# A change to a kernel

A Trainium2 kernel in raw Bass. Each change is traced through the code before it is run; then its result is given, and at the end why.

## The inputs

From the reference program:

~~~python
D_MODEL = 1024
BATCH = 1
SEQ = 1024
DEPTH = 1
DEC_BATCH = 8
DEC_SEQ = 1
PAST_LEN = 2048
PAGE_SIZE = 128
HEAD_DIM = 64
MIX_WIDTH = D_MODEL
N_HEADS_A = MIX_WIDTH // 2 // HEAD_DIM
N_HEADS_B = MIX_WIDTH // 2 // HEAD_DIM
N_KV_B = N_HEADS_B // 4
GQA_GROUP = N_HEADS_B // N_KV_B
A_PATTERNS = ((128, 1), (512, 4), (2048, 16))
A_WINDOW_MAX = 2048
B_WINDOW = 128
BLK = 128
D_FF = 2816
NUM_BUCKETS = 32
MAX_DISTANCE = 2048
N_HEADS_TOTAL = N_HEADS_A + N_HEADS_B
ALPHA = (2 * DEPTH) ** 0.25
BETA = (8 * DEPTH) ** -0.25
LN_EPS = 1e-5
NEG = -1e30
SCALE = HEAD_DIM ** -0.5
PROJ_COLS = 3 * N_HEADS_A * HEAD_DIM + N_HEADS_B * HEAD_DIM + 2 * N_KV_B * HEAD_DIM
kernel_name = "hymba_dilated_swa_sink_macaron_deepnorm_step"
~~~

The reference program's inputs, by name, type and shape:

~~~text
x_prompt: float32 [1, 1024, 1024]
x_sample: float32 [8, 1, 1024]
cache_a_k: float32 [1, 8, 2048, 8, 64]
cache_a_v: float32 [1, 8, 2048, 8, 64]
cache_b_k: float32 [1, 8, 128, 2, 64]
cache_b_v: float32 [1, 8, 128, 2, 64]
c_prompt: float32 [1, 1024]
c_sample: float32 [8, 1024]
rel_bias: float32 [32, 16]
w_ada: float32 [1, 1024, 9216]
b_ada: float32 [1, 9216]
ffn1_wg: float32 [1, 1024, 2816]
ffn1_wu: float32 [1, 1024, 2816]
ffn1_wd: float32 [1, 2816, 1024]
w_in: float32 [1, 1024, 2304]
w_out: float32 [1, 1024, 1024]
sinks: float32 [1, 8]
ffn2_wg: float32 [1, 1024, 2816]
ffn2_wu: float32 [1, 1024, 2816]
ffn2_wd: float32 [1, 2816, 1024]
ln_g: float32 [1, 3, 1024]
ln_b: float32 [1, 3, 1024]
~~~

## The kernel

This version passes the check below. Parts that the changes do not touch are left out, as marked.

~~~python
import math
from contextlib import ExitStack
import numpy as np
import concourse.bass as bass
from concourse import mybir
P = 128
D = 1024
KT = D // P
TP = 1024
NS = 8
T = TP + NS
TB = TP // P
NG = 3
TG = T // NG
PG = TG - NS
FF = 2816
FT = FF // P
CH = FT // 2
HD = 64
# ... lines 20 to 23 left out
MT = MODS * KT
NC1 = 1 + NS
ALPHA = 2.0 ** 0.25
EPS = 1e-5
NEG = -1e30
UNIT_D = NG * KT
# ... lines 30 to 33 left out
AXX = mybir.AxisListType.X
class Arena:
    def __init__(self, nc):
        self.nc, self.base = nc, (nc.sbuf_base + 31) // 32 * 32
    def at(self, name, shape, dtype, offset):
        size = 4 * int(np.prod(shape[1:]))
        assert offset % 32 == 0 and self.base + offset + size <= self.nc.sbuf_usable_end, (name, offset, size)
        return self.nc.alloc_sbuf_tensor_at(name, shape, dtype, offset=self.base + offset)
def up32(n):
    return (n + 31) // 32 * 32
class Numbers:
    def __init__(self, steps):
        self.of = {s: n + 1 for n, s in enumerate(steps)}
        self.total = len(self.of)
    def __getitem__(self, step):
        return self.of[step]
# ... lines 50 to 64 left out
    for kind, step in enumerate(STEPS_OF):
# ... lines 66 to 71 left out
    rows = np.arange(NS * NH)
# ... lines 73 to 75 left out
def build(nc, io):
    ctx = ExitStack()
    with ctx:
        arena = Arena(nc)
        def sem(name):
            return ctx.enter_context(nc.semaphore(name))
# ... lines 82 to 84 left out
        Y = arena.at("Y", [P, KT, T], F32, off); off += 4 * KT * T
        HOFF = off
        Hhi = arena.at("Hhi", [P, KT, T], F32R, off); off += 4 * KT * T
        Hlo = arena.at("Hlo", [P, KT, T], F32R, off); off += 4 * KT * T
# ... lines 89 to 101 left out
        meanw = arena.at("meanw", [P, P], F32, off); off += 4 * P
# ... lines 103 to 106 left out
        A9 = arena.at("A9", [P, KT, NC1], F32, off); off += 4 * KT * NC1
        B9 = arena.at("B9", [P, KT, NC1], F32, off); off += 4 * KT * NC1
        G9 = arena.at("G9", [P, KT, NC1], F32, off); off += 4 * KT * NC1
        yS = arena.at("yS", [P, KT, NS], F32, off); off += 4 * KT * NS
        yv = arena.at("yv", [P, 2, KT], F32, off); off += 4 * 2 * KT
        epst = arena.at("epst", [P, 8], F32, off); off += 32
# ... lines 113 to 129 left out
        o = LNOFF
# ... lines 131 to 140 stand in the diff
        CROW = arena.at("CROW", [NC1 * KT, P], F32, HOFF + 4 * TB * D + 4 * D + 4 * P)
        OUTT = [arena.at(f"OUTT{i}", [P, D], F32, HOFF + 4 * D * i) for i in range(4)]
        OUTS = arena.at("OUTS", [NS, D], F32, HOFF + 16 * D)
        psum = ctx.enter_context(nc.psum_tensor("psum", [P, 8, 512], F32))
        bank = [psum[:, i, :] for i in range(8)]
        MISC = 7
        def group(g):
            return slice(g * TG, (g + 1) * TG)
# ... lines 149 to 159 left out
        class Stream:
            def __init__(self, name):
                self.hi, self.ready = sem(name + "_w_hi"), sem(name + "_w_ready")
        class FFN:
            def __init__(self, n):
                self.n = n
                self.w = Stream(f"ffn{n}")
                self.up_done, self.down_done = sem(f"ffn{n}_up_done"), sem(f"ffn{n}_down_done")
                self.silu_done, self.gf_done = sem(f"ffn{n}_silu_done"), sem(f"ffn{n}_gf_done")
                self.g_hi, self.g_ready = sem(f"ffn{n}_g_hi"), sem(f"ffn{n}_g_ready")
                self.y_evac = sem(f"ffn{n}_y_evac")
                names = [f"ffn{n}_wg", f"ffn{n}_wu", f"ffn{n}_wd"]
                g, u, d = (io[x][0] for x in names)
                self.wg, self.wu = (x.rearrange("(k p) n -> p k n", p=P) for x in (g, u))
                self.wd = d
# ... lines 175 to 179 left out
        ffn = {1: FFN(1), 2: FFN(2)}
# ... lines 181 to 187 left out
                count[i] += PIECES[name] // ring
# ... lines 189 to 217 stand in the diff
            sp.dma_start(RAW[raw][:, :, :], src).then_inc(raw_in[raw], 16)
        def split_hi(act, phase, slot, raw, use):
            act.wait_ge(raw_in[raw], use * 16 + 16 * (RAW_BEFORE[phase][raw] + 1))
            act.activation(Whi[slot][:, :, :], RAW[raw][:, :, :], ACT.Copy).then_inc(W[phase].hi, 1)
# ... lines 222 to 225 left out
        def after_phase(sp, phase):
            i = ORDER.index(phase)
            if i:
                before = ORDER[i - 1]
# ... lines 230 to 234 left out
        def ffn_slot_free(eng, x, c, s):
            if s < 4:
                eng.wait_ge(x.up_done, 6 * c + 3 * (s // 2 + 1))
            else:
                eng.wait_ge(x.down_done, UNIT_D * c + UNIT_D)
        def ffn_split_hi(act, x, c, s):
            ffn_slot_free(act, x, c, s)
# ... lines 242 to 249 stand in the diff
                    gate, up = bank[2 * (u % 2)], bank[2 * (u % 2) + 1]
# ... lines 251 to 257 stand in the diff
                            last = mm3(pe, bk[:, 0:TG], Whi[s][:, k, :], Wlo[s][:, k, :],
                                       Hhi[:, k, group(g)], Hlo[:, k, group(g)], k == 0, k == KT - 1)
                    last.then_inc(x.up_done, 1)
            if ada is not None:
                ada_pe(pe, ada)
            pe.wait_ge(x.w.ready, 6 * c + 3 + 6)
            for g in range(NG):
                pe.wait_ge(x.g_ready, 6 * c + g + 6)
                for d in range(KT):
                    v = KT * g + d
                    bk = bank[4 + v % 3]
                    pe.wait_ge(x.y_evac, UNIT_D * c + v + 1)
                    for j in range(2):
                        last = mm3(pe, bk[:, 0:TG], Whi[4 + j][:, d, :], Wlo[4 + j][:, d, :],
                                   Ghi[j][:, group(g)], Glo[j][:, group(g)], j == 0, j == 1)
# ... lines 273 to 278 stand in the diff
                act.wait_ge(x.gf_done, 6 * c + u + 1)
                act.activation(SIL[u % 2][:, :], bank[2 * (u % 2)][:, 0:TG], ACT.Silu).then_inc(x.silu_done, 1)
                act.wait_ge(x.down_done, UNIT_D * c + KT * (u % 3 + 1))
                act.wait_ge(x.gf_done, 6 * c + u + 3)
                act.activation(Ghi[u // 3][:, group(u % 3)], GF[u % 2][:, :], ACT.Copy).then_inc(x.g_hi, 1)
                if more and u == 2:
                    for s in (0, 1):
                        ffn_split_hi(act, x, c + 1, s)
# ... lines 287 to 300 stand in the diff
                    bk = bank[4 + v % 3]
                    n = TG if g < NG - 1 else PG
                    cols = slice(g * TG, g * TG + n)
                    dve.wait_ge(x.down_done, UNIT_D * c + v + UNIT_D + 1)
                    last = dve.scalar_tensor_tensor(Y[:, d, cols], bk[:, 0:n], G9[:, d, 0:1], Y[:, d, cols],
                                                    ALU.mult, ALU.add)
                    if g == NG - 1:
                        last = dve.tensor_tensor(yS[:, d, :], yS[:, d, :], bk[:, PG:TG], ALU.add)
# ... lines 309 to 314 stand in the diff
                pool.wait_ge(x.g_hi, 6 * c + u + 1)
                pool.tensor_tensor(Glo[j][:, group(g)], GF[u % 2][:, :], Ghi[j][:, group(g)].bitcast(F32),
                                   ALU.subtract).then_inc(x.g_ready, 1)
# ... lines 318 to 323 left out
        ADA_FIRST = 4
        ADA_ALL = MT // 6
# ... lines 326 to 347 left out
        def ada_turn_dve(dve, m):
            dve.wait_ge(ada_turned, m + 1)
            for j in range(2):
                bias = vecT[:, bass.ds(6 * m + j, 3, step=2)].unsqueeze(2).to_broadcast([P, 3, NC1])
# ... lines 352 to 355 left out
        def mod(i):
# ... lines 357 to 361 left out
        def prep(dve, shift, scale, norm, last_norm=False):
            def step(ins):
                prep_steps[0] += 1
                ins.then_inc(mod_prep, 1)
                dve.wait_ge(mod_prep, prep_steps[0])
            if scale is not None:
# ... lines 368 to 375 stand in the diff
                step(dve.tensor_tensor(B9[:, :, :], A9[:, :, :], b.unsqueeze(2).to_broadcast([P, KT, NC1]), ALU.mult))
                step(dve.tensor_tensor(B9[:, :, :], B9[:, :, :], mod(shift), ALU.add))
# ... lines 378 to 381 left out
        def prep_gate(dve, which, factor):
            for ins in (lambda: dve.tensor_scalar(G9[:, :, :], mod(which), factor, None, ALU.mult),
                        lambda: dve.memset(yS[:, :, :], 0.0)):
                prep_steps[0] += 1
                ins().then_inc(mod_prep, 1)
                dve.wait_ge(mod_prep, prep_steps[0])
        def samples_in(dve):
            for ins in (lambda: dve.tensor_tensor(yS[:, :, :], yS[:, :, :], G9[:, :, 1:], ALU.mult),
                        lambda: dve.tensor_tensor(Y[:, :, TP:], Y[:, :, TP:], yS[:, :, :], ALU.add)):
# ... lines 391 to 443 stand in the diff
                fetch(sp, phase, source(2 * i + j), 2 * i + j, j, i)
        def pair_split_hi(act, phase, done, i, j):
# ... lines 446 to 457 stand in the diff
                        last = mm3(pe, bank[u][:, 0:TG], Whi[j][:, k, :], Wlo[j][:, k, :],
                                   Hhi[:, k, group(g)], Hlo[:, k, group(g)], k == 0, k == KT - 1)
                    last.then_inc(done, 1)
# ... lines 461 to 471 left out
        def wout_source(t):
# ... lines 473 to 480 stand in the diff
                    n = TG if g < NG - 1 else PG
                    d, cols = 2 * i + j, slice(g * TG, g * TG + n)
# ... lines 483 to 499 left out
        AUG = HD + 1
        RW = NH * AUG + NH
        MAXO = NH * AUG
# ... lines 503 to 507 left out
        for i in range(2):
            qS.append(arena.at(f"qS{i}", [P, 4, P], F32, o)); o += 4 * 4 * P
        REC = []
# ... lines 511 to 516 stand in the diff
        SS = [arena.at(f"SS{i}", [P, 4, 2 * P], F32, WOFF + 4096 * i) for i in range(2)]
# ... lines 518 to 526 left out
        MR = arena.at("MR", [P, 3, RW], F32, WOFF + 16384)
# ... lines 528 to 541 left out
        t_done, t_evac, pv_done, o_evac = sem("t_done"), sem("t_evac"), sem("pv_done"), sem("o_evac")
        rec_stored = [sem(f"rec_stored{i}") for i in range(2)]
# ... lines 544 to 547 left out
        class Half:
# ... lines 549 to 553 left out
            def __init__(self, phase, i, l, even=None, half_i=None):
                self.phase, self.i, self.l = phase, i, l
                self.even = i % 2 == 0 if even is None else even
                self.half_i = i // 2 if half_i is None else half_i
            def step(self, n):
                h = self.H[self.phase]
                di, l = (self.l + n) // h, (self.l + n) % h
                i = self.i + di
                if isinstance(i, int) and i >= self.COUNT[self.phase]:
                    if self.phase == "N":
                        return None
                    return Half(self.NEXT[self.phase], 0, 0).step((i - self.COUNT[self.phase]) * h + l)
                if isinstance(i, int) and i < 0:
                    if self.phase == "L":
                        return None
                    b = self.BEFORE[self.phase]
                    return Half(b, self.COUNT[b] - 1, self.H[b] - 1).step(i * h + l + 1)
                if isinstance(i, int):
                    return Half(self.phase, i, l)
                even = self.even == (di % 2 == 0)
                half_i = self.half_i + (di // 2 if self.even else (di + 1) // 2)
                return Half(self.phase, i, l, even, half_i)
# ... lines 576 to 608 left out
            def bias(self, h):
# ... lines 610 to 621 left out
            def record(self):
                if self.phase == "N" and not self.is_b:
# ... lines 624 to 629 stand in the diff
                return 0 if self.even else 1
# ... lines 631 to 647 left out
        def stage_q(pool, hf):
# ... lines 649 to 653 left out
            for t in range(2):
                src = hf.columns(projT[:, tile + t, 0:TP], False)
                if hf.phase != "L":
                    src = src if hf.phase == "M" else src.rearrange("p (r j) -> p r j", r=1)
# ... lines 658 to 678 left out
        def max_dve(dve, hf):
            if hf is None:
                return
# ... lines 682 to 695 stand in the diff
                h = 4 * hf.hh + j
                last = dve.tensor_tensor_reduce(
# ... lines 698 to 704 stand in the diff
                return
# ... lines 706 to 712 stand in the diff
                return
            act.wait_ge(sub_done, hf.x + 1)
            s = SS[hf.parity][:, :, 0:hf.blocks * P]
            act.activation(s, s, ACT.Exp).then_inc(exp_done, 1)
# ... lines 717 to 725 left out
        def turn_act(act, hf):
# ... lines 727 to 729 left out
            src = psum[:, 4:6, :].rearrange("p a (j k q) -> p (a j) k q", j=2, k=2)[:, :, 0:nb, :]
# ... lines 731 to 741 left out
            last.then_inc(pv_done, 1)
# ... lines 743 to 751 stand in the diff
# ... lines 752 to 759 left out
            def step(ins):
                n[0] += 1
                ins.then_inc(merge_step, 1)
                dve.wait_ge(merge_step, merge_at(b, "b", n[0]))
# ... lines 764 to 772 left out
        def merge_a_dve(dve, hf):
            b = hf.i
            outs = MR[:, :, 0:MAXO].rearrange("p s (h a) -> p s h a", a=AUG)
            maxima = MR[:, :, MAXO:MAXO + NH]
            n = [0]
            def step(ins):
                n[0] += 1
                ins.then_inc(merge_step, 1)
                dve.wait_ge(merge_step, merge_at(b, "a", n[0]))
# ... lines 782 to 832 left out
        def attn_act(act, hf):
# ... lines 834 to 848 stand in the diff
        LAST = Half("N", TB - 1, 3)
        def attn_sp(sp, hf):
# ... lines 851 to 857 left out
            if hf.hh == 1:
                sp.wait_ge(o_evac, hf.x + 3)
                if hf.phase == "L":
                    rows = scr16.rearrange("(j r) c -> r j c", r=16)
# ... lines 862 to 865 left out
                else:
                    rows = scr4.rearrange("(b p r) c -> r b p c", r=4, p=P)
                    sp.dma_start(rows[bass.ds(hf.i, 1), hf.l // 2, :, :], REC[hf.l // 2][:, :]).then_inc(
                        rec_stored[hf.l // 2], 16)
        def kv_pe(pe):
            for b in range(TB):
                if b:
                    pe.wait_ge(kv_evac, 2 * b)
                for which, tiles in enumerate((list(range(TKA, TKA + 4)) + [TKB], list(range(TVA, TVA + 4)) + [TVB])):
                    for n, t in enumerate(tiles):
                        last = pe.transpose(bank[2 * which + n // 4][:, (n % 4) * P:(n % 4 + 1) * P],
# ... lines 877 to 882 stand in the diff
                    act.wait_ge(k_stored[b % 4], 16)
                act.activation(KST[b % 4][:, 0:512], bank[0], ACT.Copy)
                act.activation(KST[b % 4][:, 512:640], bank[1][:, 0:P], ACT.Copy).then_inc(kv_evac, 1)
# ... lines 886 to 930 left out
        ROWS = NS * NH
# ... lines 932 to 941 left out
        MA = arena.at("MA", [ROWS, NH, HD], F32, o); o += 4 * NH * HD
        MB = arena.at("MB", [ROWS, NH, HD], F32, o); o += 4 * NH * HD
# ... lines 944 to 1040 left out
        def samp_dve_run(dve):
            def step(name, ins):
                ins.then_inc(samp_dve, 1)
                dve.wait_ge(samp_dve, samp_at[name])
# ... lines 1045 to 1065 left out
            step("bias", dve.tensor_tensor(SR[:, :, 0:P], bank[0][0:ROWS, :].rearrange("p (s k) -> p s k", s=4),
                                           SBIAS[:, :, 0:P], ALU.add))
# ... lines 1068 to 1090 left out
            own = who[:, NS:NS + NH].unsqueeze(2).to_broadcast([ROWS, NH, HD])
# ... lines 1092 to 1101 left out
        def samp_act_run(act):
# ... lines 1103 to 1106 left out
            act.activation(SV1[:, ESINK], SV1[:, SINK], ACT.Exp, bias=SV1[:, 3:4]).then_inc(samp_act, 1)
        def out_half(eng, b, half):
            rows = P if b < TB else NS
            dst = OUTT[b % 4] if b < TB else OUTS
# ... lines 1111 to 1117 stand in the diff
            else:
                eng.wait_ge(out_act, b + 1)
                eng.tensor_copy(out, src).then_inc(out_ready, 1)
        @block.sync
        def _(sp):
# ... lines 1123 to 1136 left out
                sp.dma_start(bias_rows[k], BST[k % 2][:, :, :].rearrange("p h e -> p (h e)")).then_inc(bias_st[k % 2], 16)
# ... lines 1138 to 1144 stand in the diff
                ada_fetch(sp, c + ADA_FIRST + 1)
# ... lines 1146 to 1174 left out
        def _(pool):
# ... lines 1176 to 1181 left out
            for name in ORDER:
                pool.sem_inc(W[name].ready, 3 if name.startswith("ffn") else 2)
            for n in (1, 2):
                pool.sem_inc(ffn[n].g_ready, 2)
            pool.memset(REL[:, :], 1.0).then_inc(one_set, 1)
# ... lines 1187 to 1201 stand in the diff
            pool.wait_ge(kv_evac, 2 * TB)
# ... lines 1203 to 1220 left out
            with pool.Fori(0, KT // 2) as i:
                for j in range(2):
# ... lines 1223 to 1230 stand in the diff
        XU = TB // 4 * KT
        @block.scalar
        def _(act):
# ... lines 1234 to 1237 left out
            for u in range(XU):
                act.wait_ge(setup_pe, 3 + u)
                k, h = u // 2, u % 2
                act.activation(Y[:, k, h * 512:(h + 1) * 512], bank[2 + u % 4][:, :], ACT.Copy).then_inc(setup_act, 1)
            act.wait_ge(setup_pe, 3 + XU)
            act.activation(Y[:, :, TP:], bank[6][:, 0:KT * NS].rearrange("p (k n) -> p k n", n=NS),
# ... lines 1244 to 1259 stand in the diff
            kv_act(act)
# ... lines 1261 to 1278 left out
# ... lines 1279 to 1291 stand in the diff
        def _(dve):
            for n in (1, 2):
                dve.sem_inc(ffn[n].gf_done, 2)
                dve.sem_inc(ffn[n].y_evac, 3)
# ... lines 1296 to 1317 left out
            dve.wait_ge(ada_evac, 2 * ADA_FIRST + 1)
# ... lines 1319 to 1338 stand in the diff
            dve.memset(parts[0:HD, 0:1], 1.0)
# ... lines 1340 to 1350 left out
            with dve.Fori(0, KT // 2) as i:
# ... lines 1352 to 1370 stand in the diff
        def _(pe):
            for n in (1, 2):
                pe.sem_inc(ffn[n].up_done, 6)
                pe.sem_inc(ffn[n].down_done, UNIT_D)
# ... lines 1375 to 1405 left out
            with pe.Fori(0, ADA_FIRST) as m:
                ada_pe(pe, m)
# ... lines 1408 to 1420 stand in the diff
# ... lines 1421 to 1431 left out
            values_pe(pe, LAST)
# ... lines 1433 to 1452 stand in the diff
    import numpy as _np
# ... lines 1454 to 1458 left out
    for name, a in list(inputs.items()) + list(constants().items()):
        a = _np.ascontiguousarray(a)
        arrays[f"in_{name}"] = a
        io[name] = nc.dram_tensor(f"in_{name}", a.shape, _mybir.dt.from_np(a.dtype), kind="ExternalInput").ap()
    for name, shape in OUTPUTS:
        io[name] = nc.dram_tensor(f"out_{name}", shape, _mybir.dt.float32, kind="ExternalOutput").ap()
# ... lines 1465 to 1467 left out
~~~

## The check

Each version is built for the chip and then run in the instruction-level simulator with its race detector on. The run must end, and the outputs must be finite and agree with the reference within bounds. A version can fail by a data race, a semaphore race, a deadlock, NaN or inf, wrong values, a read of memory that it has not written, or a refusal by the build. The simulator fills memory that was never written with NaN and refuses most reads of bytes that still belong to an earlier tile.

## Change 1, to the kernel above

~~~diff
--- before.py
+++ after.py
@@ -131,10 +131,13 @@
         for i in range(3):
             ADA.append(arena.at(f"ADA{i}", [P, KT, 2 * P], F32, o)); o += 4 * KT * 2 * P
         o = LNOFF
-        SQ = arena.at("SQ", [P, KT, TG], F32, o); o += 4 * KT * TG
-        HF = arena.at("HF", [P, KT, TG], F32, o); o += 4 * KT * TG
-        SUM = arena.at("SUM", [P, TG], F32, o); o += up32(4 * TG)
-        RSTD = arena.at("RSTD", [P, TG], F32, o); o += up32(4 * TG)
+        NT = []
+        for i in range(2):
+            NT.append(arena.at(f"NT{i}", [P, KT, TG], F32, o)); o += 4 * KT * TG
+        RSTD = []
+        for g in range(NG):
+            RSTD.append(arena.at(f"RSTD{g}", [P, TG], F32, o)); o += up32(4 * TG)
+        SQ = arena.at("SQ", [P, KT, T], F32, HOFF + 4 * KT * T)
         XTOK = arena.at("XTOK", [P, TB, D], F32, HOFF)
         XSMP = arena.at("XSMP", [NS, D], F32, HOFF + 4 * TB * D)
         VROW = arena.at("VROW", [MT + 6 * KT, P], F32, HOFF + 4 * TB * D + 4 * D)
@@ -189,29 +192,23 @@
         ORDER = ["ffn1", "proj", "wout", "ffn2"]
         proj_done, proj_evac = sem("proj_done"), sem("proj_evac")
         wout_done, wout_evac = sem("wout_done"), sem("wout_evac")
+        ln_mean, ln_centered, ln_squared, ln_var = (sem(x) for x in ("ln_mean", "ln_centered", "ln_squared", "ln_var"))
+        ln_std, ln_rstd, ln_scaled, ln_hi = (sem(x) for x in ("ln_std", "ln_rstd", "ln_scaled", "ln_hi"))
+        ln_lo, ln_y, ln_small, ln_shifted = (sem(x) for x in ("ln_lo", "ln_y", "ln_small", "ln_shifted"))
+        resid_done = sem("resid_done")
         class Norm:
-            def __init__(self, name, norm, mod):
-                self.norm, self.mod = norm, mod
-                self.dve, self.act = sem(f"{name}_dve"), sem(f"{name}_act")
-                self.pool, self.pe = sem(f"{name}_pool"), sem(f"{name}_pe")
-                dve, act, pool, pe = [], [], [], []
-                if norm and name != "init":
-                    dve += ["prep"]
-                for g in range(NG):
-                    if norm:
-                        dve += [(g, s) for s in ("sum", "center", "sumsq", "recip", "scale")]
-                        act += [(g, "square"), (g, "std")]
-                        pe += [(g, "mean"), (g, "var")]
-                    if mod:
-                        dve += [(g, "h")] + ([(g, "hs_mul"), (g, "hs_add")] if g == NG - 1 else [])
-                        act += [(g, "hi")]
-                        pool += [(g, "lo")]
-                    dve += [(g, "y")]
-                self.n_dve, self.n_act = Numbers(dve), Numbers(act)
-                self.n_pool, self.n_pe = Numbers(pool), Numbers(pe)
-        init = Norm("init", False, True)
-        ln = {1: Norm("ln1", True, True), 2: Norm("ln2", True, True), 3: Norm("ln3", True, False)}
-        H_READY = {"ffn1": init, "proj": ln[1], "ffn2": ln[2]}
+            def __init__(self, i):
+                self.i, self.norm, self.mod = i, i > 0, i < 3
+            def at(self, g):
+                return NG * self.i + g + 1
+            def n_at(self, g):
+                return NG * (self.i - 1) + g + 1
+            def half_at(self, g, half):
+                return 2 * (NG * self.i + g) + half + 1
+        init = Norm(0)
+        ln = {i: Norm(i) for i in (1, 2, 3)}
+        MEAN_BANK, VAR_BANK = (0, 1, 2), (7, 6, 5)
+        INPUT = {"ffn1": init, "proj": ln[1], "ffn2": ln[2]}
         block = ctx.enter_context(nc.Block())
         def fetch(sp, phase, src, q, raw, use):
             sp.wait_ge(W[phase].ready, q + 1)
@@ -242,8 +239,7 @@
             split_hi(act, f"ffn{x.n}", s, s % 3, 2 * c + s // 3)
         def ffn_split_lo(pool, x, c, s):
             split_lo(pool, f"ffn{x.n}", s, s % 3, 6 * c + s)
-        def ffn_pe(pe, x, c, ada=None):
-            hready, hsem = H_READY[f"ffn{x.n}"], H_READY[f"ffn{x.n}"].pool
+        def ffn_pe(pe, x, c, ada=None, norm=None):
             for j in range(2):
                 for g in range(NG):
                     u = 3 * j + g
@@ -251,7 +247,7 @@
                     if g == 0:
                         pe.wait_ge(x.w.ready, 6 * c + 3 + 2 * (j + 1))
                     if j == 0:
-                        pe.wait_ge(hsem, hready.n_pool[(g, "lo")])
+                        pe.wait_ge(ln_lo, INPUT[f"ffn{x.n}"].half_at(g, 1))
                     pe.wait_ge(x.gf_done, 6 * c + u + 1)
                     for bk, s in ((gate, 2 * j), (up, 2 * j + 1)):
                         for k in range(KT):
@@ -273,6 +269,9 @@
                     last.then_inc(x.down_done, 1)
                 if ada is not None and g == 0:
                     ada_turn_pe(pe, ada)
+                if norm is not None and g:
+                    pe.wait_ge(x.y_evac, UNIT_D * (CH - 1) + KT * g + 3)
+                    mean_pe(pe, norm, g - 1)
         def ffn_act(act, x, c, more):
             for u in range(6):
                 act.wait_ge(x.up_done, 6 * c + u + 7)
@@ -287,14 +286,18 @@
             if more:
                 for s in range(2, 6):
                     ffn_split_hi(act, x, c + 1, s)
-        def ffn_dve(dve, x, c, ada=None):
+        def ffn_dve(dve, x, c, ada=None, before=None, norm=None):
             for u in range(6):
+                if before is not None and u < NG:
+                    norm_y(dve, before, u)
                 dve.wait_ge(x.silu_done, 6 * c + u + 1)
                 dve.wait_ge(x.g_ready, 6 * c + u + 1)
                 dve.tensor_tensor(GF[u % 2][:, :], SIL[u % 2][:, :], bank[2 * (u % 2) + 1][:, 0:TG],
                                   ALU.mult).then_inc(x.gf_done, 1)
             if ada is not None:
                 ada_dve(dve, ada)
+            if before is not None:
+                dve.wait_ge(ln_y, before.at(NG - 1))
             for g in range(NG):
                 for d in range(KT):
                     v = KT * g + d
@@ -309,6 +312,8 @@
                     last.then_inc(x.y_evac, 1)
                 if ada is not None and g == 0:
                     ada_turn_dve(dve, ada)
+                if norm is not None and g == 1:
+                    center(dve, norm, 0)
         def ffn_pool(pool, x, c, more):
             for u in range(6):
                 j, g = u // 3, u % 3
@@ -368,8 +373,6 @@
                 step(dve.tensor_scalar(A9[:, :, :], mod(scale), 1.0, None, ALU.add))
             if norm is None:
                 step(dve.tensor_copy(B9[:, :, :], mod(shift)))
-                step(dve.memset(yv[:, 0, :], ALPHA))
-                step(dve.memset(yv[:, 1, :], 0.0))
                 return
             g, b = lnv("g", norm), lnv("b", norm)
             if scale is not None:
@@ -391,53 +394,135 @@
                 prep_steps[0] += 1
                 ins().then_inc(mod_prep, 1)
                 dve.wait_ge(mod_prep, prep_steps[0])
-        def norm_dve(dve, n, g):
-            def step(name, ins):
-                ins.then_inc(n.dve, 1)
-                dve.wait_ge(n.dve, n.n_dve[(g, name)])
+        def sum_pe(pe, out, src):
+            for k in range(KT):
+                last = pe.matmul(out, meanw[:, :], src(k), start=(k == 0), stop=(k == KT - 1))
+            return last
+        def mean_pe(pe, n, g):
+            sum_pe(pe, bank[MEAN_BANK[g]][:, 0:TG], lambda k: Y[:, k, group(g)]).then_inc(ln_mean, 1)
+        def var_pe(pe, n, g):
+            pe.wait_ge(ln_squared, n.n_at(g))
+            sum_pe(pe, bank[VAR_BANK[g]][:, 0:TG], lambda k: SQ[:, k, group(g)]).then_inc(ln_var, 1)
+        def norm_pe(pe, n):
+            pe.wait_ge(resid_done, n.i)
+            if n.i == 2:
+                mean_pe(pe, n, 0)
+                mean_pe(pe, n, 1)
+            var_pe(pe, n, 0)
+            mean_pe(pe, n, 2)
+            var_pe(pe, n, 1)
+            var_pe(pe, n, 2)
+        def center(dve, n, g):
             y = Y[:, :, group(g)]
+            dve.wait_ge(ln_mean, n.n_at(g))
+            mean = bank[MEAN_BANK[g]][:, 0:TG].unsqueeze(1).to_broadcast([P, KT, TG])
+            dve.tensor_tensor(y, y, mean, ALU.subtract).then_inc(ln_centered, 1)
+        small_steps = [0]
+        def scaled(dve, n, g):
+            def step(ins):
+                small_steps[0] += 1
+                ins.then_inc(ln_small, 1)
+                dve.wait_ge(ln_small, small_steps[0])
+            cols = PG if g == NG - 1 and n.mod else TG
+            own = slice(g * TG, g * TG + cols)
             if n.norm:
-                step("sum", dve.tensor_reduce(SUM[:, :], y.rearrange("p k t -> p t k"), AXX, ALU.add))
-                dve.wait_ge(n.pe, n.n_pe[(g, "mean")])
-                mean = bank[MISC][:, 0:TG].unsqueeze(1).to_broadcast([P, KT, TG])
-                step("center", dve.tensor_tensor(y, y, mean, ALU.subtract))
-                dve.wait_ge(n.act, n.n_act[(g, "square")])
-                step("sumsq", dve.tensor_reduce(SUM[:, :], SQ[:, :, :].rearrange("p k t -> p t k"), AXX, ALU.add))
-                dve.wait_ge(n.act, n.n_act[(g, "std")])
-                step("recip", dve.reciprocal(RSTD[:, :], RSTD[:, :]))
-                rstd = RSTD[:, :].unsqueeze(1).to_broadcast([P, KT, TG])
-                step("scale", dve.tensor_tensor(y, y, rstd, ALU.mult))
-            if n.mod:
-                if g:
-                    dve.wait_ge(n.pool, n.n_pool[(g - 1, "lo")])
-                for k in range(KT):
-                    last = dve.tensor_scalar(HF[:, k, :], Y[:, k, group(g)], A9[:, k, 0:1], B9[:, k, 0:1],
-                                             ALU.mult, ALU.add)
-                step("h", last)
-                if g == NG - 1:
-                    step("hs_mul", dve.tensor_tensor(HF[:, :, PG:], Y[:, :, TP:], A9[:, :, 1:], ALU.mult))
-                    step("hs_add", dve.tensor_tensor(HF[:, :, PG:], HF[:, :, PG:], B9[:, :, 1:], ALU.add))
+                dve.wait_ge(ln_std, n.n_at(g))
+                dve.reciprocal(RSTD[g][:, :], RSTD[g][:, :]).then_inc(ln_rstd, 1)
+                dve.wait_ge(ln_rstd, n.n_at(g))
+                dve.wait_ge(ln_centered, n.n_at(g))
+            if n.mod and g == 2:
+                dve.wait_ge(ln_lo, n.half_at(0, 1))
+            if n.mod and g == NG - 1:
+                ys, ts = Y[:, :, TP:], NT[g % 2][:, :, PG:]
+                if n.norm:
+                    step(dve.tensor_tensor(ts, ys, RSTD[g][:, PG:].unsqueeze(1).to_broadcast([P, KT, NS]), ALU.mult))
+                    step(dve.tensor_tensor(ts, ts, A9[:, :, 1:], ALU.mult))
+                else:
+                    step(dve.tensor_tensor(ts, ys, A9[:, :, 1:], ALU.mult))
+                step(dve.tensor_tensor(ts, ts, B9[:, :, 1:], ALU.add))
             for k in range(KT):
-                last = dve.tensor_scalar(Y[:, k, group(g)], Y[:, k, group(g)], yv[:, 0, k:k + 1],
-                                         yv[:, 1, k:k + 1], ALU.mult, ALU.add)
-            step("y", last)
-        def norm_act(act, n, g):
+                out = NT[g % 2][:, k, 0:cols] if n.mod else Y[:, k, own]
+                gain = A9[:, k, 0:1] if n.mod else yv[:, 0, k:k + 1]
+                if n.norm:
+                    last = dve.scalar_tensor_tensor(out, Y[:, k, own], gain, RSTD[g][:, 0:cols], ALU.mult, ALU.mult)
+                else:
+                    last = dve.tensor_scalar(out, Y[:, k, own], gain, None, ALU.mult)
+                if k % 4 == 3:
+                    last.then_inc(ln_scaled, 1)
+        def norm_dve(dve, n):
             if n.norm:
-                act.wait_ge(n.dve, n.n_dve[(g, "center")])
-                act.activation(SQ[:, :, :], Y[:, :, group(g)], ACT.Square).then_inc(n.act, 1)
-                act.wait_ge(n.pe, n.n_pe[(g, "var")])
-                act.activation(RSTD[:, :], bank[MISC][:, 0:TG], ACT.Sqrt, bias=epst[:, 0:1]).then_inc(n.act, 1)
-            if n.mod:
-                act.wait_ge(n.dve, n.n_dve[(g, "hs_add" if g == NG - 1 else "h")])
-                act.activation(Hhi[:, :, group(g)], HF[:, :, :], ACT.Copy).then_inc(n.act, 1)
-        def norm_pool(pool, n, g):
-            pool.wait_ge(n.act, n.n_act[(g, "hi")])
-            pool.tensor_tensor(Hlo[:, :, group(g)], HF[:, :, :], Hhi[:, :, group(g)].bitcast(F32),
-                               ALU.subtract).then_inc(n.pool, 1)
-        def norm_pe(pe, n, g):
-            for name, src in (("mean", "sum"), ("var", "sumsq")):
-                pe.wait_ge(n.dve, n.n_dve[(g, src)])
-                pe.matmul(bank[MISC][:, 0:TG], meanw[:, :], SUM[:, :], start=True, stop=True).then_inc(n.pe, 1)
+                center(dve, n, 1)
+                scaled(dve, n, 0)
+                center(dve, n, 2)
+                scaled(dve, n, 1)
+                scaled(dve, n, 2)
+            else:
+                for g in range(NG):
+                    scaled(dve, n, g)
+        def norm_y(dve, n, g):
+            dve.wait_ge(ln_scaled, n.half_at(g, 1))
+            y = Y[:, :, group(g)]
+            if not n.norm:
+                dve.tensor_scalar(y, y, ALPHA, None, ALU.mult).then_inc(ln_y, 1)
+                return
+            for k in range(KT):
+                y = Y[:, k, group(g)]
+                last = dve.scalar_tensor_tensor(y, y, yv[:, 0, k:k + 1], RSTD[g][:, :], ALU.mult, ALU.mult)
+            small_steps[0] += 1
+            last.then_inc(ln_small, 1)
+            dve.wait_ge(ln_small, small_steps[0])
+            for k in range(KT):
+                y = Y[:, k, group(g)]
+                last = dve.tensor_scalar(y, y, yv[:, 1, k:k + 1], None, ALU.add)
+            last.then_inc(ln_y, 1)
+        def square(act, n, g):
+            act.wait_ge(ln_centered, n.n_at(g))
+            act.activation(SQ[:, :, group(g)], Y[:, :, group(g)], ACT.Square).then_inc(ln_squared, 1)
+        def std(act, n, g):
+            act.wait_ge(ln_var, n.n_at(g))
+            act.activation(RSTD[g][:, :], bank[VAR_BANK[g]][:, 0:TG], ACT.Sqrt, bias=epst[:, 0:1]).then_inc(ln_std, 1)
+        def shifted_hi(act, n, g):
+            cols = PG if g == NG - 1 and n.mod else TG
+            own = slice(g * TG, g * TG + cols)
+            for k in range(KT):
+                if k % 4 == 0:
+                    act.wait_ge(ln_scaled, n.half_at(g, k // 4))
+                src = NT[g % 2][:, k, 0:cols] if n.mod else Y[:, k, own]
+                dst = Hhi[:, k, own] if n.mod else Y[:, k, own]
+                last = act.activation(dst, src, ACT.Identity, bias=B9[:, k, 0:1] if n.mod else yv[:, 1, k:k + 1])
+                if n.mod and g == NG - 1 and k % 4 == 3:
+                    last = act.activation(Hhi[:, k - 3:k + 1, TP:], NT[g % 2][:, k - 3:k + 1, PG:], ACT.Copy)
+                if k % 4 == 3:
+                    last.then_inc(ln_hi, 1)
+        def norm_act(act, n):
+            if n.norm:
+                square(act, n, 0)
+                square(act, n, 1)
+                std(act, n, 0)
+                shifted_hi(act, n, 0)
+                square(act, n, 2)
+            for g in range(NG):
+                if n.norm and g:
+                    std(act, n, g)
+                if g or not n.norm:
+                    shifted_hi(act, n, g)
+        def norm_pool(pool, n):
+            for g in range(NG):
+                cols = PG if g == NG - 1 else TG
+                own = slice(g * TG, g * TG + cols)
+                for half in range(2):
+                    ks = slice(4 * half, 4 * half + 4)
+                    pool.wait_ge(ln_scaled, n.half_at(g, half))
+                    pool.tensor_tensor(SQ[:, ks, own], NT[g % 2][:, ks, 0:cols],
+                                       B9[:, ks, 0:1].to_broadcast([P, 4, cols]), ALU.add).then_inc(ln_shifted, 1)
+                    pool.wait_ge(ln_hi, n.half_at(g, half))
+                    pool.wait_ge(ln_shifted, n.half_at(g, half))
+                    last = pool.tensor_tensor(Hlo[:, ks, own], SQ[:, ks, own], Hhi[:, ks, own].bitcast(F32),
+                                              ALU.subtract)
+                    if g == NG - 1:
+                        last = pool.tensor_tensor(Hlo[:, ks, TP:], NT[g % 2][:, ks, PG:], Hhi[:, ks, TP:].bitcast(F32),
+                                                  ALU.subtract)
+                    last.then_inc(ln_lo, 1)
         win = io["w_in"][0].rearrange("(k p) n -> p k n", p=P)
         def pair_fetch(sp, phase, source, i):
             for j in range(2):
@@ -446,12 +531,11 @@
             if done is not None:
                 act.wait_ge(done, NG * (2 * i + j) - NG)
             split_hi(act, phase, j, j, i)
-        def pair_pe(pe, phase, done, evac, i, h_numbers=None, h_sem=None):
+        def pair_pe(pe, phase, done, evac, i, h_numbers, h_sem):
             for j in range(2):
                 pe.wait_ge(W[phase].ready, 2 * i + j + 3)
                 for g in range(NG):
-                    if h_sem is not None:
-                        pe.wait_ge(h_sem, h_numbers[g])
+                    pe.wait_ge(h_sem, h_numbers[g])
                     u = NG * j + g
                     pe.wait_ge(evac, 6 * i + u + 1)
                     for k in range(KT):
@@ -473,8 +557,7 @@
             return wout[:, :, bass.ds(t * P, P)]
         out_ready, out_pe, out_act = sem("out_ready"), sem("out_pe"), sem("out_act")
         out_slot = [sem(f"out_slot{i}") for i in range(4)]
-        def dve_mark(dve, n):
-            dve.nop().then_inc(n.dve, 1)
+        OUT_BANKS = ((3, 4), (0, 1))
         def wout_dve(dve, i):
             for j in range(2):
                 for g in range(NG):
@@ -511,6 +594,7 @@
         for i in range(2):
             REC.append(arena.at(f"REC{i}", [P, RW], F32, o)); o += up32(4 * RW)
         small = arena.at("small", [P, 8, 3 * NH], F32, o); o += 4 * 8 * 3 * NH
+        MAXR = arena.at("MAXR", [P, 4, 4], F32, o); o += 64
         parts = arena.at("parts", [P, 2], F32, o); o += 32
         sinkb = arena.at("sinkb", [P, NH], F32, o); o += 4 * NH
         assert o <= HOFF + 8 * KT * T, o - HOFF - 8 * KT * T
@@ -624,6 +708,10 @@
                     return MR[:, 0, :]
                 return REC[self.unit_parity][:, :]
             @property
+            def maxima(self):
+                slot = self.l if self.H[self.phase] == 4 else self.l + (0 if self.even else 2)
+                return MAXR[:, slot, :]
+            @property
             def unit_parity(self):
                 if self.phase == "M":
                     return self.l // 2
@@ -682,14 +770,8 @@
             dve.wait_ge(qk_done, hf.x + 3)
             if hf.step(-2) is not None:
                 dve.wait_ge(t_done, hf.step(-2).y + 3)
-            if hf.hh == 0:
-                if hf.phase == "L":
-                    if not (isinstance(hf.i, int) and hf.i < 2):
-                        dve.wait_ge(rec_stored[hf.unit_parity], 32 * hf.half_i)
-                elif hf.phase == "M":
-                    dve.wait_ge(rec_stored[hf.unit_parity], 128 + 16 * hf.i)
-                elif isinstance(hf.i, int) and hf.i < 2 and hf.is_b:
-                    dve.wait_ge(rec_stored[hf.unit_parity], 192)
+            if hf.step(-4) is not None:
+                dve.wait_ge(o_evac, hf.step(-4).x + 3)
             n = hf.blocks * P
             dve.sem_inc(max_begun, 1)
             for j in range(4):
@@ -698,7 +780,7 @@
                     SS[hf.parity][:, j, 0:n],
                     bank[2 * hf.parity + j % 2][:, (j // 2) * 2 * P:(j // 2) * 2 * P + n], hf.bias(h),
                     SCALE, sinkb[:, h:h + 1] if hf.is_b else -3.0e38, ALU.add, ALU.max,
-                    hf.record[:, MAXO + h:MAXO + h + 1])
+                    hf.maxima[:, j:j + 1])
             last.then_inc(max_done, 1)
         def sub_pool(pool, hf):
             if hf is None:
@@ -706,7 +788,7 @@
             pool.wait_ge(max_done, hf.x + 3)
             n = hf.blocks * P
             s = SS[hf.parity][:, :, 0:n]
-            m = hf.record[:, MAXO + 4 * hf.hh:MAXO + 4 * hf.hh + 4].unsqueeze(2).to_broadcast([P, 4, n])
+            m = hf.maxima.unsqueeze(2).to_broadcast([P, 4, n])
             pool.tensor_tensor(s, s, m, ALU.subtract).then_inc(sub_done, 1)
         def exp_act(act, hf):
             if hf is None:
@@ -743,9 +825,19 @@
         def values_dve(dve, hf):
             if hf is None:
                 return
+            if hf.hh == 0:
+                if hf.phase == "L":
+                    if not (isinstance(hf.i, int) and hf.i < 2):
+                        dve.wait_ge(rec_stored[hf.unit_parity], 32 * hf.half_i)
+                elif hf.phase == "M":
+                    dve.wait_ge(rec_stored[hf.unit_parity], 128 + 16 * hf.i)
+                elif isinstance(hf.i, int) and hf.i < 2 and hf.is_b:
+                    dve.wait_ge(rec_stored[hf.unit_parity], 192)
             dve.wait_ge(pv_done, hf.x + 3)
             c = 4 * hf.hh * AUG
-            dve.tensor_copy(hf.record[:, c:c + 4 * AUG], bank[6 + hf.parity][:, 0:4 * AUG]).then_inc(o_evac, 1)
+            m = MAXO + 4 * hf.hh
+            dve.tensor_copy(hf.record[:, c:c + 4 * AUG], bank[6 + hf.parity][:, 0:4 * AUG])
+            dve.tensor_copy(hf.record[:, m:m + 4], hf.maxima).then_inc(o_evac, 1)
         STEPS_B, STEPS_A = 4, 9
         def merge_at(b, what, n):
             return (STEPS_A + STEPS_B) * b + (STEPS_B if what == "a" else 0) + n
@@ -834,15 +926,15 @@
             if mix_due(hf):
                 mix_act(act, hf.i - 1)
             turn_act(act, hf)
+            exp_act(act, hf.step(2))
             if merge_due(hf.step(-1)):
                 merge_exp_act(act, hf.step(-1))
-            exp_act(act, hf.step(2))
         def attn_dve(dve, hf):
             before = hf.step(-1)
             values_dve(dve, before)
+            max_dve(dve, hf.step(2))
             if merge_due(before):
                 (merge_b_dve if before.is_b else merge_a_dve)(dve, before)
-            max_dve(dve, hf.step(2))
         def attn_pool(pool, hf):
             stage_q(pool, hf.step(3))
             sub_pool(pool, hf.step(2))
@@ -877,6 +969,7 @@
                                             projT[:, t, b * P:(b + 1) * P], ident[:, :])
                 last.then_inc(kv_turned, 1)
         def kv_act(act):
+            act.wait_ge(ln_y, ln[1].at(NG - 1))
             for b in range(TB):
                 act.wait_ge(kv_turned, b + 1)
                 if b >= 4:
@@ -1111,7 +1204,7 @@
             eng.wait_ge(out_pe, b + 1)
             if 4 <= b < TB:
                 eng.wait_ge(out_slot[b % 4], 16 * (b // 4))
-            src = bank[2 * (b % 2) + half][0:rows, :]
+            src = bank[OUT_BANKS[b % 2][half]][0:rows, :]
             out = dst[0:rows, half * 512:(half + 1) * 512]
             if half:
                 eng.activation(out, src, ACT.Copy).then_inc(out_act, 1)
@@ -1138,7 +1231,7 @@
             with sp.Fori(1, ADA_FIRST) as m:
                 ada_fetch(sp, m)
             ffn_fetch_chunk(sp, ffn[1], 0)
-            sp.wait_ge(init.pool, init.n_pool[(NG - 1, "lo")])
+            sp.wait_ge(ln_lo, init.half_at(NG - 1, 1))
             ada_fetch(sp, ADA_FIRST)
             with sp.Fori(0, ADA_ALL - ADA_FIRST - 1) as c:
                 ffn_fetch_chunk(sp, ffn[1], c + 1)
@@ -1187,15 +1280,13 @@
             pool.sem_inc(t_evac, 1)
             for s in range(6):
                 ffn_split_lo(pool, ffn[1], 0, s)
-            for g in range(NG):
-                norm_pool(pool, init, g)
+            norm_pool(pool, init)
             with pool.Fori(0, CH - 1) as c:
                 ffn_pool(pool, ffn[1], c, True)
             ffn_pool(pool, ffn[1], CH - 1, False)
             for j in range(2):
                 split_lo(pool, "proj", j, j, j)
-            for g in range(NG):
-                norm_pool(pool, ln[1], g)
+            norm_pool(pool, ln[1])
             with pool.Fori(1, PT // 2) as i:
                 for j in range(2):
                     split_lo(pool, "proj", j, j, 2 * i + j)
@@ -1223,8 +1314,7 @@
                     split_lo(pool, "wout", j, j, 2 * i + j)
             for s in range(6):
                 ffn_split_lo(pool, ffn[2], 0, s)
-            for g in range(NG):
-                norm_pool(pool, ln[2], g)
+            norm_pool(pool, ln[2])
             with pool.Fori(0, CH - 1) as c:
                 ffn_pool(pool, ffn[2], c, True)
             ffn_pool(pool, ffn[2], CH - 1, False)
@@ -1244,16 +1334,14 @@
                            ACT.Copy).then_inc(setup_act, 1)
             for s in range(6):
                 split_hi(act, "ffn1", s, s % 3, s // 3)
-            for g in range(NG):
-                norm_act(act, init, g)
+            norm_act(act, init)
             with act.Fori(0, CH - 1) as c:
                 ffn_act(act, ffn[1], c, True)
             ffn_act(act, ffn[1], CH - 1, False)
             act.wait_ge(ffn[1].up_done, 6 * CH + 6)
             for j in range(2):
                 pair_split_hi(act, "proj", None, 0, j)
-            for g in range(NG):
-                norm_act(act, ln[1], g)
+            norm_act(act, ln[1])
             with act.Fori(0, PT // 2 - 1) as i:
                 proj_act(act, i, True)
             proj_act(act, PT // 2 - 1, False)
@@ -1279,13 +1367,12 @@
             act.wait_ge(wout_done, NG * KT)
             for s in range(6):
                 split_hi(act, "ffn2", s, s % 3, s // 3)
-            for g in range(NG):
-                norm_act(act, ln[2], g)
+            norm_act(act, ln[2])
             with act.Fori(0, CH - 1) as c:
                 ffn_act(act, ffn[2], c, True)
             ffn_act(act, ffn[2], CH - 1, False)
-            for g in range(NG):
-                norm_act(act, ln[3], g)
+            act.wait_ge(ffn[2].up_done, 6 * CH + 6)
+            norm_act(act, ln[3])
             for b in range(TB + 1):
                 out_half(act, b, 1)
         @block.vector
@@ -1319,20 +1406,23 @@
             prep(dve, 0, 1, None)
             prep_gate(dve, 2, 0.5)
             dve.wait_ge(setup_act, 2 + XU)
-            for g in range(NG):
-                norm_dve(dve, init, g)
-            with dve.Fori(0, ADA_ALL - ADA_FIRST) as c:
+            norm_dve(dve, init)
+            ffn_dve(dve, ffn[1], 0, ADA_FIRST, before=init)
+            with dve.Fori(1, ADA_ALL - ADA_FIRST) as c:
                 ffn_dve(dve, ffn[1], c, c + ADA_FIRST)
-            with dve.Fori(ADA_ALL - ADA_FIRST, CH) as c:
+            with dve.Fori(ADA_ALL - ADA_FIRST, CH - 1) as c:
                 ffn_dve(dve, ffn[1], c)
+            ffn_dve(dve, ffn[1], CH - 1, norm=ln[1])
             dve.wait_ge(ada_evac, 2 * ADA_ALL + 1)
             dve.wait_ge(ffn[1].y_evac, UNIT_D * CH + 3)
             samples_in(dve)
+            dve.sem_inc(resid_done, 1)
             prep(dve, 3, 4, 0)
             prep_gate(dve, 5, 1.0)
-            dve_mark(dve, ln[1])
+            norm_dve(dve, ln[1])
             for g in range(NG):
-                norm_dve(dve, ln[1], g)
+                norm_y(dve, ln[1], g)
+            dve.wait_ge(ln_y, ln[1].at(NG - 1))
             kv_dve(dve)
             samp_dve_run(dve)
             dve.memset(BIAS16[HD:, :, 0:HD], NEG / SCALE)
@@ -1352,19 +1442,20 @@
                 wout_dve(dve, i)
             dve.wait_ge(wout_evac, NG * KT + 6)
             samples_in(dve)
+            dve.sem_inc(resid_done, 1)
             prep(dve, 6, 7, 1)
             prep_gate(dve, 8, 0.5)
-            dve_mark(dve, ln[2])
-            for g in range(NG):
-                norm_dve(dve, ln[2], g)
-            with dve.Fori(0, CH) as c:
+            center(dve, ln[2], 0)
+            norm_dve(dve, ln[2])
+            ffn_dve(dve, ffn[2], 0, before=ln[2])
+            with dve.Fori(1, CH - 1) as c:
                 ffn_dve(dve, ffn[2], c)
+            ffn_dve(dve, ffn[2], CH - 1, norm=ln[3])
             dve.wait_ge(ffn[2].y_evac, UNIT_D * CH + 3)
             samples_in(dve)
+            dve.sem_inc(resid_done, 1)
             prep(dve, None, None, 2, last_norm=True)
-            dve_mark(dve, ln[3])
-            for g in range(NG):
-                norm_dve(dve, ln[3], g)
+            norm_dve(dve, ln[3])
             for b in range(TB + 1):
                 out_half(dve, b, 0)
         @block.tensor
@@ -1408,13 +1499,13 @@
                 ada_turn_pe(pe, m)
             with pe.Fori(0, ADA_ALL - ADA_FIRST) as c:
                 ffn_pe(pe, ffn[1], c, c + ADA_FIRST)
-            with pe.Fori(ADA_ALL - ADA_FIRST, CH) as c:
+            with pe.Fori(ADA_ALL - ADA_FIRST, CH - 1) as c:
                 ffn_pe(pe, ffn[1], c)
-            for g in range(NG):
-                norm_pe(pe, ln[1], g)
-            lo = [ln[1].n_pool[(g, "lo")] for g in range(NG)]
+            ffn_pe(pe, ffn[1], CH - 1, norm=ln[1])
+            norm_pe(pe, ln[1])
+            lo = [ln[1].half_at(g, 1) for g in range(NG)]
             with pe.Fori(0, PT // 2) as i:
-                pair_pe(pe, "proj", proj_done, proj_evac, i, lo, ln[1].pool)
+                pair_pe(pe, "proj", proj_done, proj_evac, i, lo, ln_lo)
             pe.wait_ge(proj_evac, NG * PT + 6)
             kv_pe(pe)
             pe.wait_ge(kv_evac, 2 * TB)
@@ -1433,20 +1524,19 @@
             mix_pe(pe, TB - 1)
             with pe.Fori(0, KT // 2) as i:
                 pair_pe(pe, "wout", wout_done, wout_evac, i, MIX_READY, mix_split)
-            for g in range(NG):
-                norm_pe(pe, ln[2], g)
-            with pe.Fori(0, CH) as c:
+            norm_pe(pe, ln[2])
+            with pe.Fori(0, CH - 1) as c:
                 ffn_pe(pe, ffn[2], c)
-            for g in range(NG):
-                norm_pe(pe, ln[3], g)
-            pe.wait_ge(ln[3].dve, ln[3].n_dve[(NG - 1, "y")])
+            ffn_pe(pe, ffn[2], CH - 1, norm=ln[3])
+            norm_pe(pe, ln[3])
             for b in range(TB + 1):
                 cols = slice(b * P, (b + 1) * P) if b < TB else slice(TP, T)
                 rows = P if b < TB else NS
+                pe.wait_ge(ln_hi, ln[3].half_at(min((b * P + rows - 1) // TG, NG - 1), 1))
                 if b >= 2:
                     pe.wait_ge(out_ready, b - 1)
                 for k in range(KT):
-                    last = pe.transpose(bank[2 * (b % 2) + k // 4][0:rows, (k % 4) * P:(k % 4 + 1) * P],
+                    last = pe.transpose(bank[OUT_BANKS[b % 2][k // 4]][0:rows, (k % 4) * P:(k % 4 + 1) * P],
                                         Y[:, k, cols], ident[:, :])
                 last.then_inc(out_pe, 1)
 def kernel(**inputs):
~~~

### Trace

**Step 1. The hunks in order.**
- Arena: SQ, HF, SUM and RSTD become NT0/NT1 and RSTD0..2 at LNOFF. SQ moves to HOFF + 4·KT·T, the bytes of Hlo.
- Semaphores: per-norm counters become the global `ln_*` and `resid_done`. Means use banks 0, 1, 2; variances use 7, 6, 5.
- ffn_pe waits on `ln_lo` and issues two early means. ffn_dve gains `norm_y` and `center(0)`.
- prep loses two memsets of yv. The norm bodies are rewritten.
- pair_pe always waits on lo. OUT_BANKS becomes (3,4),(0,1).
- Attention: MAXR is added, `rec_stored` waits move into values_dve, and exp and max move ahead of the merges.
- kv_act waits on `ln_y`. Drivers peel loop ends, and output waits on `ln_hi` per group.

**Step 2. Space.** The old area was 2·11008 + 2·1376 = 24768 bytes; the new one is 22016 + 3·1376 = 26144. MAXR adds 64. LNOFF, the arena end and the start of the HOFF sum are left out, so neither total can be formed.

**Step 3. Do the semaphore numbers agree?** `half_at` is 2(3i+g)+half+1, with two increments per group from `if k % 4 == 3`. Init gives 1..6, ln1 7..12, ln2 13..18, ln3 19..24. `ln_lo` and `ln_shifted` stop at 18, and no wait asks for more. `n_at` counts 1..9 for mean, centered, squared, var, std and rstd. `ln_y` runs 1..9; kv_act asks for 6. `resid_done` reaches 1, 2, 3. Each counter has one incrementing engine and rises in order 0, 1, 2 per norm.

**Step 4. Is the early mean early?** In the last chunk c=10. After g=1 PE waits for 240+8+3=251, which with the preload of 3 means all eight group-0 units have landed. After g=2 it waits for 259, which covers group 1. Samples are columns 1024..1031, in group 2, whose mean follows `resid_done`. samples_in waits on each of its steps before `dve.sem_inc(resid_done, 1)`, so that increment does not outrun the data.

**Step 5. Are the mean banks free?** Unit u=4 used banks 0 and 1; PE has waited for g_ready 6c+7, which follows u=4's SILU and gate product. Bank 0 is free at mean 0. After g=2 the wait was 6c+8, so u=5's banks 2 and 3 are finished too. Down units use 4, 5 and 6, away from banks 0 to 2. Variances into 7, 6 and 5 follow `resid_done`, after all y_evac and ada_evac.

**Step 6. Can norms deadlock?** PE for ln2: mean0, mean1, var0, mean2, var1, var2. DVE: center0, center1, scaled0, center2, scaled1, scaled2. Act: square0, square1, std0, hi0, square2, std1, hi1, std2, hi2. var0 needs square0; scaled0 needs std0; hi0 needs scaled0; square2 needs center2, which needs mean2, issued after var0. Every wait points backwards. scaled2 waits for pool's group 0, which needs only scaled0 and hi0. For ln1 and ln3, DVE centers group 0 after its g=1 units, while PE issues mean0 after its own g=1 units, so no cycle forms.

**Step 7. Does SQ on Hlo clobber live data?** Squares of ln1 follow Act's wait `up_done, 6 * CH + 6`, all 66 units plus the preload. ln2's follow `wout_done, NG * KT`, and ln3's follow the newly added up_done wait. Pool's first SQ write for g follows ln_scaled(g), hence std, var(g) and PE's read of those columns. Pool then subtracts in place at identical addresses, after waiting `ln_shifted`; columns of other groups are disjoint. Samples go straight from NT to Hlo. During init the region held setup rows; DVE reaches scaled only after `setup_act, 2 + XU` and prep. The earlier setup lines are partly left out.

**Step 8. NT and RSTD.** Groups 0 and 2 share NT0. `dve.wait_ge(ln_lo, n.half_at(0, 1))` closes reuse, since pool's lo itself waited on Act's hi. ADA appears to share this area, as SP waits for init's last lo before ADA_FIRST. For init, norm_y touches only Y and the immediate ALPHA, so a refilled ADA does no harm and the removed yv memsets have no reader. RSTD of ln1 is read until ln_y 6, which kv_act awaits and DVE awaits before kv_dve.

**Step 9. norm_y against other readers of Y.** Square(g) ended before std(g). With `n.mod`, Act and pool read NT, not Y. The second pass waits on ln_small. ffn_dve waits for `ln_y` at group 2 before accumulating. For ln3 Act adds yv in place after ln_scaled, and PE transposes after ln_hi: b=2 spans columns 256..383 and asks for group 1; b=8 ends at 1031 and asks for group 2.

**Step 10. Does the next PE phase hit a mean bank still being read?** In ffn2, u=0 writes banks 0 and 1 after lo of group 0 only, and bank 1 holds group 1's mean. DVE issues `center(dve, n, 1)` before `scaled(dve, n, 0)`. The Trainium skill's VectorE page warns that queue order does not make a result visible to the next instruction. Act's std0 does not depend on center1. But the later DVE instruction's completion follows the earlier one's in a strict FIFO whose pipeline drains between operations, and this hazard concerns reads of PSUM, already consumed. u=1 takes banks 2 and 3 after lo of group 1, with center 2 ahead of scaled 1: the same argument. Projection uses bank g after lo(g). Output takes 3 and 4, then 0 and 1, while std still reads 6 and 5, so there is no shared bank.

**Step 11. Operands.** `Identity` with a [P,1] bias is the engine's own affine form. B9[:, ks, 0:1] broadcasts to [P,4,cols], matching NT's slice. Pool touches only SBUF. The fp32 matmul moves 344 columns into one bank with start at k=0.

**Step 12. Numbers.** The affine is split: gain·y·rstd in NT, then bias in Act and again in pool. Hi plus lo reproduces pool's sum to fp32. The samples add B9 inside NT and use Copy. Consistent.

**Step 13. Maxima.** Four-half phases use slots 0..3 by l; L uses l+0 or l+2 by parity, so reuse distance is four, across phases too. max_dve(step 2) waits for o_evac of step −2, already evacuated in the previous trip. Pool's read precedes exp and pv, thus o_evac. values_dve copies the maxima after pv_done and after the moved `rec_stored` waits, and o_evac sits on the second copy, so the store sees both.

**Step 14. Reordered merges.** DVE issues max(step 2) before merging; pool's sub needs it, Act's exp needs sub, and merge_exp follows. Max no longer writes a record, so moving it ahead of a merge overwrites nothing. The merge bodies are partly left out.

**Step 15. Forecast.** No printed line yields a fault. The riskiest new access is ffn2's write of bank 1 after group 0's lo; DVE's order of center(1) before scaled(0), carried by ln_scaled, closes it. The remaining doubts are the unseen overlays past LNOFF + 24768 and the unseen space sums. The version is expected to pass.

Verdict before the run: it passes the check (chance of passing: 77 in 100).

### Result

The version passed the check.

## Why change 1 passed

A near version was refused by the build:

~~~text
ValueError: I-845: Engine Pool is invalid for TensorScalarPtr instruction. Must be DVE. A scalar_tensor_tensor runs only on the Vector engine (DVE), and the compiler refuses the program. Use nc.vector.scalar_tensor_tensor
  line 1550, in kernel: build(nc, io)
  line 1262, in build: @block.gpsimd
  line 1278, in _: norm_pool(pool, init)
  line 515, in norm_pool: last = pool.scalar_tensor_tensor(Hlo[:, k, own], NT[g % 2][:, k, 0:cols], B9[:, k, 0:1],
~~~

From that version to this one (the hunks that bear on the fault; one other is left out):

~~~diff
--- before.py
+++ after.py
@@ -195,5 +195,6 @@
         ln_mean, ln_centered, ln_squared, ln_var = (sem(x) for x in ("ln_mean", "ln_centered", "ln_squared", "ln_var"))
         ln_std, ln_rstd, ln_scaled, ln_hi = (sem(x) for x in ("ln_std", "ln_rstd", "ln_scaled", "ln_hi"))
-        ln_lo, ln_y, ln_small, resid_done = (sem(x) for x in ("ln_lo", "ln_y", "ln_small", "resid_done"))
+        ln_lo, ln_y, ln_small, ln_shifted = (sem(x) for x in ("ln_lo", "ln_y", "ln_small", "ln_shifted"))
+        resid_done = sem("resid_done")
         class Norm:
             def __init__(self, i):
@@ -510,14 +511,17 @@
                 cols = PG if g == NG - 1 else TG
                 own = slice(g * TG, g * TG + cols)
-                for k in range(KT):
-                    if k % 4 == 0:
-                        pool.wait_ge(ln_hi, n.half_at(g, k // 4))
-                    last = pool.scalar_tensor_tensor(Hlo[:, k, own], NT[g % 2][:, k, 0:cols], B9[:, k, 0:1],
-                                                     Hhi[:, k, own].bitcast(F32), ALU.add, ALU.subtract)
-                    if g == NG - 1 and k % 4 == 3:
-                        last = pool.tensor_tensor(Hlo[:, k - 3:k + 1, TP:], NT[g % 2][:, k - 3:k + 1, PG:],
-                                                  Hhi[:, k - 3:k + 1, TP:].bitcast(F32), ALU.subtract)
-                    if k % 4 == 3:
-                        last.then_inc(ln_lo, 1)
+                for half in range(2):
+                    ks = slice(4 * half, 4 * half + 4)
+                    pool.wait_ge(ln_scaled, n.half_at(g, half))
+                    pool.tensor_tensor(SQ[:, ks, own], NT[g % 2][:, ks, 0:cols],
+                                       B9[:, ks, 0:1].to_broadcast([P, 4, cols]), ALU.add).then_inc(ln_shifted, 1)
+                    pool.wait_ge(ln_hi, n.half_at(g, half))
+                    pool.wait_ge(ln_shifted, n.half_at(g, half))
+                    last = pool.tensor_tensor(Hlo[:, ks, own], SQ[:, ks, own], Hhi[:, ks, own].bitcast(F32),
+                                              ALU.subtract)
+                    if g == NG - 1:
+                        last = pool.tensor_tensor(Hlo[:, ks, TP:], NT[g % 2][:, ks, PG:], Hhi[:, ks, TP:].bitcast(F32),
+                                                  ALU.subtract)
+                    last.then_inc(ln_lo, 1)
         win = io["w_in"][0].rearrange("(k p) n -> p k n", p=P)
         def pair_fetch(sp, phase, source, i):
~~~

The easiest place to break is the low half of the split in `norm_pool`. It must form NT + B9 − Hhi on Pool, which is three operands. The near version did so with `pool.scalar_tensor_tensor(Hlo[:, k, own], ...)`, and the build stopped: "Engine Pool is invalid for TensorScalarPtr instruction. Must be DVE". That rule comes from the message; the GPSIMD page describes `tensor_tensor` on that engine.

The passing version uses two instructions. `pool.tensor_tensor(SQ[:, ks, own], ..., ALU.add)` adds B9 through `to_broadcast([P, 4, cols])`, and a second `tensor_tensor` subtracts `Hhi`. The intermediate needs storage, and `SQ` lies at `HOFF + 4 * KT * T`, exactly on `Hlo`, so the second instruction works in place.

`pool.wait_ge(ln_shifted, n.half_at(g, half))` holds the subtraction until the addition has completed. `pool.wait_ge(ln_scaled, ...)` starts the write into `SQ` only after DVE has scaled that half. For a real norm this follows `ln_std` and `ln_var`, so PE has finished reading the squares of group g. The result of dropping either wait is not run.

The trace in hindsight. The forecast was right. Steps 7 and 12 decided it for the rewritten lines: the overlay of `SQ` on `Hlo`, the `ln_shifted` wait and the hi plus lo sum. One sentence of step 10 is false: "Act's std0 does not depend on center1". `norm_act` issues `square(act, n, 1)` before `std(act, n, 0)`, and `square` waits for `ln_centered` of group 1. So `ln_std` of group 0 comes only after center 1 has completed, and `scaled(dve, n, 0)` waits for that `ln_std`. `square(act, n, 2)` ahead of `std(act, n, 1)` does the same for center 2. The access that step 15 calls riskiest is therefore closed by semaphores, and not merely by DVE's issue order. Step 11 is thin: "Pool touches only SBUF" tests the memory, not whether Pool accepts the operation, which is the rule the near version broke. The pass settles the space doubt of steps 2 and 15 for the build, and the unseen overlays as far as the checker goes. Step 8's sharing with ADA was a guess, step 13's reuse "across phases too" leaned on left-out counts, and step 14 on left-out merge bodies. The FIFO argument of step 10 is not needed here, and no run shown tests it on a chip.

To carry over. When elementwise work with a per-partition scalar and two tensors is placed on Pool, check that Pool accepts that instruction. If it is split into two `tensor_tensor` steps, check who last read the scratch bytes and what wait separates the two steps.
